# A change to a kernel

A Trainium2 kernel in raw Bass. Each change is traced through the code before it is run; then its result is given, and at the end why.

## The inputs

From the reference program:

~~~python
D_MODEL = 1024
BATCH = 1
SEQ = 512
DEPTH = 2
CHUNK = 128
A_GROUPS = 4
A_GROUP_DIM = 128
A_WIDTH = A_GROUPS * A_GROUP_DIM
DIL_WINDOWS = (128, 512, 2048)
DIL_RATES = (1, 4, 16)
N_DIL = 3
B_HEADS = 8
B_HEAD_DIM = 64
B_WIDTH = B_HEADS * B_HEAD_DIM
ROPE_DIM = B_HEAD_DIM // 4
ROPE_THETA = 500000.0
C_WIDTH = 512
C_KERNEL = 31
D_WIDTH = 512
D_KERNEL = 3
D_FF = -(-8 * D_MODEL // (3 * 256)) * 256
EPS = 1e-6
NEG_INF = -1e30
AB_IN = 2 * A_WIDTH + 3 * N_DIL * B_HEADS * B_HEAD_DIM
AB_OUT = A_WIDTH + B_WIDTH
CD_IN = 2 * C_WIDTH + 3 * D_WIDTH
CD_OUT = C_WIDTH + D_WIDTH
N_AB = (DEPTH + 1) // 2
N_CD = DEPTH // 2
kernel_name = 'hybrid_gmlp_dilattn_conformer_shortconv'
_drawn_inputs = setup_inputs
def setup_inputs(seed: int = 0) -> dict:
    key = jax.random.key(seed)
    ks = jax.random.split(key, 24)
    f32 = jnp.float32
    def nrm(k, shape, scale):
        return jax.random.normal(k, shape, f32) * scale
    def gain(k, shape):
        return 1.0 + 0.05 * jax.random.normal(k, shape, f32)
    return {
        'x': jax.random.normal(ks[0], (BATCH, SEQ, D_MODEL), f32),
        'ab_norm_g': gain(ks[1], (N_AB, D_MODEL)),
        'ab_w_in': nrm(ks[2], (N_AB, D_MODEL, AB_IN), D_MODEL ** -0.5),
        'sgu_norm_g': gain(ks[3], (N_AB, A_WIDTH)),
        'sgu_norm_b': nrm(ks[4], (N_AB, A_WIDTH), 0.02),
        'sgu_w': nrm(ks[5], (N_AB, A_GROUPS, CHUNK, CHUNK), 0.5 * CHUNK ** -0.5),
        'sgu_bias': gain(ks[6], (N_AB, A_GROUPS, CHUNK)),
        'q_norm_g': gain(ks[7], (N_AB, N_DIL, B_HEAD_DIM)),
        'k_norm_g': gain(ks[8], (N_AB, N_DIL, B_HEAD_DIM)),
        'ab_w_out': nrm(ks[9], (N_AB, AB_OUT, D_MODEL), AB_OUT ** -0.5),
        'cd_norm_g': gain(ks[10], (N_CD, D_MODEL)),
        'cd_w_in': nrm(ks[11], (N_CD, D_MODEL, CD_IN), D_MODEL ** -0.5),
        'conv_c_w': nrm(ks[12], (N_CD, C_KERNEL, C_WIDTH), C_KERNEL ** -0.5),
        'conv_c_b': nrm(ks[13], (N_CD, C_WIDTH), 0.02),
        'c_ln_g': gain(ks[14], (N_CD, C_WIDTH)),
        'c_ln_b': nrm(ks[15], (N_CD, C_WIDTH), 0.02),
        'conv_d_w': nrm(ks[16], (N_CD, D_KERNEL, D_WIDTH), D_KERNEL ** -0.5),
        'cd_w_out': nrm(ks[17], (N_CD, CD_OUT, D_MODEL), CD_OUT ** -0.5),
        'ffn_norm_g': gain(ks[18], (DEPTH, D_MODEL)),
        'ffn_w_gate': nrm(ks[19], (DEPTH, D_MODEL, D_FF), D_MODEL ** -0.5),
        'ffn_w_up': nrm(ks[20], (DEPTH, D_MODEL, D_FF), D_MODEL ** -0.5),
        'ffn_w_down': nrm(ks[21], (DEPTH, D_FF, D_MODEL), D_FF ** -0.5),
    }
def setup_inputs(seed=0):
    import zlib
    import numpy as np
    out = dict(_drawn_inputs(seed))
    spreads = {}
    factors = {'sgu_norm_g': 5.646,
     'sgu_norm_b': 26.966,
     'q_norm_g': 8.0,
     'k_norm_g': 8.0,
     'conv_c_b': 4.637,
     'c_ln_g': 3.362,
     'c_ln_b': 8.0,
     'sgu_bias': 3.072}
    for name, (base, spread) in spreads.items():
        noise = np.random.default_rng([zlib.crc32(name.encode()), seed]).standard_normal(out[name].shape)
        drawn = base * np.exp(spread * noise) if base else spread * noise
        out[name] = __import__('jax').numpy.asarray(drawn.astype(out[name].dtype))
    for name, factor in factors.items():
        out[name] = (out[name] * factor).astype(out[name].dtype)
    return out
~~~

## The kernel

This version passes the check below. Parts that the changes do not touch are left out, as marked.

~~~python
from contextlib import ExitStack
import concourse.bass as bass
from concourse import mybir
F32 = mybir.dt.float32
F32R = mybir.dt.float32r
I32 = mybir.dt.int32
ALU = mybir.AluOpType
ACT = mybir.ActivationFunctionType
P = 128
HEAD = 64
T = 512
D = 1024
KD = D // P
FF = 2816
NF = FF // P
TB = T // P
HALF = NF // 2
PAIRS = 4
NB_SLOTS = 9
A_SLOTS = 8
AB_SLOTS = A_SLOTS + NB_SLOTS * PAIRS + NB_SLOTS
GU_SLOTS = 2 * NF
DN_SLOTS = 2 * KD
CD_SLOTS = 20
CDO_SLOTS = 8
C_TAPS = 31
D_TAPS = 3
PRODS = 8
KEYS = T + 2 * P
EPS = 1e-6
MAGIC = 1597463007.0
BIG = 3.0e38
S_PAIR = A_SLOTS
S_FFN0 = AB_SLOTS
S_DN0 = S_FFN0 + GU_SLOTS
S_CD = S_DN0 + DN_SLOTS
S_FFN1 = S_CD + CD_SLOTS + CDO_SLOTS
S_DN1 = S_FFN1 + GU_SLOTS
V_QK = 0
V_AB, V_F0, V_CD, V_F1 = 6, 14, 22, 30
V_CW = 38
V_CB = V_CW + 4 * C_TAPS
V_LG = V_CB + 4
V_LB = V_LG + 4
V_DW = V_LB + 4
V_SG = V_DW + 4 * D_TAPS
V_SB = V_SG + 4
V_N = V_SB + 4
C_ID = 0
C_HM = 128
C_1024 = 130
C_512 = 131
C_AVG = 132
C_ONES = C_AVG + 128
C_N = C_ONES + 128
MISC = 2
SC = 3
PT = 5
WSUM = 5
OB = 7
STAT, BC = 7, 6
def build(nc, x_cls, x_nat, w_ab, w_dn0, w_cd, w_dn1, vecs_d, consts_d, sgu_bias_d, sguw_d, masks_d, rope_d, out):
    with ExitStack() as ctx:
        def alloc(c, name, shape, dt=F32):
            return c.enter_context(nc.sbuf_tensor(name, shape, dt))
        def sem(name):
            return ctx.enter_context(nc.semaphore(name))
# ... lines 68 to 76 left out
        vecs = alloc(ctx, "vecs", [P, V_N])
# ... lines 78 to 89 left out
        with ExitStack() as ab:
# ... lines 91 to 96 left out
            wide = alloc(ab, "wide", [P, 2 * T])
            with ExitStack() as a:
                vg = alloc(a, "vg", [P, 4, T])
                gate_bias = alloc(a, "gate_bias", [P, 4, P])
                u = alloc(a, "u", [P, 4, T])
                sguw = alloc(a, "sguw", [P, 4, P])
                sgu_bias = alloc(a, "sgu_bias", [P, 4, P])
                ln_scale = alloc(a, "ln_scale", [P, TB])
                ln_shift = alloc(a, "ln_shift", [P, TB])
                bn = alloc(a, "bn", [P, TB, 6])
                mv = alloc(a, "mv", [P, TB, 2])
            with ExitStack() as b:
                sm = alloc(b, "sm", [P, KEYS])
                prob = alloc(b, "prob", [P, KEYS])
                prob_t = alloc(b, "prob_t", [P, KEYS])
                v_cur = alloc(b, "v_cur", [P, 3, TB, P])
                mask_3 = alloc(b, "mask_3", [P, KEYS])
                masks_012 = alloc(b, "masks_012", [P, TB - 1, KEYS])
                masks = [masks_012[:, 0, :], masks_012[:, 1, :], masks_012[:, 2, :], mask_3[:]]
        with ExitStack() as ffn:
            h_hi = alloc(ffn, "h_hi", [P, NF, T], F32R)
            h_lo = alloc(ffn, "h_lo", [P, NF, T], F32R)
            g_act = alloc(ffn, "g_act", [P, 2, T])
        with ExitStack() as cd:
            ccat_hi = alloc(cd, "ccat_hi", [P, KD, T], F32R)
            ccat_lo = alloc(cd, "ccat_lo", [P, KD, T], F32R)
            c_in = alloc(cd, "c_in", [P, 4, T])
            c_acc = alloc(cd, "c_acc", [P, 4, T])
            c_gate = alloc(cd, "c_gate", [P, 2, T])
            c_sig = alloc(cd, "c_sig", [P, 2, T])
            d_y = alloc(cd, "d_y", [P, 2, T])
# ... lines 128 to 131 left out
        ps = ctx.enter_context(nc.psum_tensor("ps", [P, 8, T], F32))
# ... lines 133 to 137 left out
        masks_loaded = [sem(f"masks_loaded_{r}") for r in range(TB)]
# ... lines 139 to 145 left out
        a_lin, gelu_done, sguw_masked, vt_ready, ln_ready, mix_ready, cat_f, cat_h, cat_l = (
            sem(n) for n in ("a_lin", "gelu_done", "sguw_masked", "vt_ready", "ln_ready", "mix_ready",
                             "cat_f", "cat_h", "cat_l"))
        qkv_used, qk_cur_ready = sem("qkv_used"), sem("qk_cur_ready")
        scores_ready, scores_used, exp_done, probs_ready, pt_ready, pt_out, pv_done = (
            sem(n) for n in ("scores_ready", "scores_used", "exp_done", "probs_ready", "pt_ready", "pt_out",
                             "pv_done"))
        misc_ready, misc_used, rq_ready = sem("misc_ready"), sem("misc_used"), sem("rq_ready")
        out_ready, out_used = sem("out_ready"), sem("out_used")
        up_used, lin_ready, silu_done, h_f, h_h, h_ready, dn_used = (
            sem(n) for n in ("up_used", "lin_ready", "silu_done", "h_f", "h_h", "h_ready", "dn_used"))
        cd_used, cgate_act, ccat_h, ccat_l, mean_ready, xc_ready = (
            sem(n) for n in ("cd_used", "cgate_act", "ccat_h", "ccat_l", "mean_ready", "xc_ready"))
        dz_ready = sem("dz_ready")
        ln_factors, wsum_ready, sgu_bias_ready = sem("ln_factors"), sem("wsum_ready"), sem("sgu_bias_ready")
        tap0_done = sem("tap0_done")
        conv = [sem(f"conv_{i}") for i in range(4)]
        c_ready, prod_ready, prod_added = sem("c_ready"), sem("prod_ready"), sem("prod_added")
        cn_ready, csilu_done, cdo_ready, stored = (
            sem(n) for n in ("cn_ready", "csilu_done", "cdo_ready", "stored"))
        def raw_ab(s):
            return raw[:, (s % 3) * KD * P:(s % 3 + 1) * KD * P]
        def raw_late(q, tiles):
            return raw[:, (q % 4) * HALF * P:((q % 4) * HALF + tiles) * P]
        def hi_lo_ab(s):
            o = (s % 3) * 16 * P
            return split[:, o:o + KD * P], split[:, o + KD * P:o + 2 * KD * P]
        def hi_lo_late(q, tiles):
            o = (q % 2) * 22 * P
            return split[:, o:o + tiles * P], split[:, o + tiles * P:o + 2 * tiles * P]
        def natural(ap):
            return ap.rearrange("p (i r) -> p r i", r=TB)
        def classes(ap):
            return ap.rearrange("p (r i) -> p r i", r=TB)
        block = ctx.enter_context(nc.Block())
        @block.sync
        def _(sp):
            def load(dst, src, s_):
                sp.dma_start(dst, src).then_inc(s_, 16)
            def slot(dram, index, dst, s_):
                load(dst, dram[index, :, :] if isinstance(index, int) else
                     dram[bass.ds(index, 1), :, :].rearrange("a p n -> p (a n)"), s_)
# ... lines 188 to 193 left out
                    slot(w_ab, s, raw_ab(s), raw3[s])
            load(consts[:], consts_d, const_loaded)
            load(sguw[:], sguw_d, a_loaded)
            load(sgu_bias[:], sgu_bias_d, a_loaded)
            load(rope[:], rope_d, rope_loaded)
            def ring_of_three(i):
                for b in range(3):
                    sp.wait_ge(lo_ready, 3 * i + (b - 2))
                    slot(w_ab, 3 * i + b, raw_ab(b), raw3[b])
            with sp.Fori(1, 5) as i:
                ring_of_three(i)
            sp.wait_ge(mix_ready, 4)
            for r in range(TB - 1):
                load(masks[r], masks_d[:, r, :], masks_loaded[r])
            ring_of_three(5)
            ring_of_three(6)
            sp.wait_ge(cat_l, 4)
            load(masks[TB - 1], masks_d[:, TB - 1, :], masks_loaded[TB - 1])
            sp.wait_ge(xg_ready, KD)
            sp.wait_ge(sq_used, KD)
            load(xres[:], x_nat, xnat_loaded)
            with sp.Fori(7, 17) as i:
                ring_of_three(i)
            for s in (51, 52):
                sp.wait_ge(lo_ready, s - 2)
                slot(w_ab, s, raw_ab(s), raw3[s % 3])
            def phase(dram, start, n, tiles, at, skip=0):
                with sp.Fori(skip, n // 4) as i:
                    for b in range(4):
                        sp.wait_ge(lo_ready, 4 * i + (start + b - 3))
                        slot(dram, 4 * i + (at + b), raw_late(b, tiles), raw4[b])
# ... lines 225 to 235 left out
            sp.wait_ge(stored, 16 * KD)
        @block.gpsimd
        def _(pool):
            def lo_part(s, src, hi_lo):
                hi, lo = hi_lo
                pool.wait_ge(hi_ready, s + 1)
                pool.tensor_tensor(lo, src, hi.bitcast(F32), ALU.subtract).then_inc(lo_ready, 1)
            for s in range(3):
                lo_part(s, raw_ab(s), hi_lo_ab(s))
            pool.wait_ge(a_loaded, 32)
            pool.affine_select(out=sguw[:], in_=sguw[:], compare_op=ALU.is_ge, fill=0.0, base=0,
                               pattern=[[0, 4], [1, P]], channel_multiplier=-1).then_inc(sguw_masked, 1)
            with pool.Fori(1, 17) as i:
                for b in range(3):
                    lo_part(3 * i + b, raw_ab(b), hi_lo_ab(b))
            for s in (51, 52):
                lo_part(s, raw_ab(s), hi_lo_ab(s))
            def lo_phase(start, n, tiles):
                with pool.Fori(0, n // 4) as i:
                    for b in range(4):
                        lo_part(4 * i + (start + b), raw_late(b, tiles), hi_lo_late(b, tiles))
            lo_phase(S_FFN0, GU_SLOTS, KD)
            lo_phase(S_DN0, DN_SLOTS, HALF)
            p = 0
            def add_product():
                nonlocal p
                i, d = POOL_TAPS[p]
                p += 1
                pool.wait_ge(prod_ready, p)
                if p > 1:
                    pool.wait_ge(prod_added, p - 1)
                if p == C_TAPS:
                    pool.wait_ge(conv[1], TILE1_TAPS)
                if p == 1:
                    pool.wait_ge(tap0_done, 1)
                pool.tensor_tensor(c_acc[:, i, d:T], c_acc[:, i, d:T], prods[:, (p - 1) % PRODS, 0:T - d], ALU.add)\
                    .then_inc(prod_added, 1)
# ... lines 273 to 280 left out
        def _(act):
            def hi_late(s, q, tiles, fills):
                act.wait_ge(raw4[q % 4], fills)
                act.wait_ge(slot_done, s - 1)
                act.activation(hi_lo_late(q, tiles)[0], raw_late(q, tiles), ACT.Copy).then_inc(hi_ready, 1)
            def x_hi(k, col):
                gain = vecs[:, col + k:col + k + 1]
                act.activation(xg_hi[:, k, :], xres[:, k, :], ACT.Identity, scale=gain).then_inc(xh_ready, 1)
            def x_square(k, h, m):
                if m >= 2:
                    act.wait_ge(sq_used, m - 1)
                act.activation(sq_buf[:, h, :], xres[:, k, :], ACT.Square).then_inc(sq_ready, 1)
            def first_hi(s):
                act.wait_ge(raw3[s], 16)
                act.activation(hi_lo_ab(s)[0], raw_ab(s), ACT.Copy).then_inc(hi_ready, 1)
            first_hi(0)
            act.wait_ge(vecs_loaded, 16)
# ... lines 298 to 304 left out
            def gelu(j):
                act.wait_ge(a_lin, j + 1)
                dst = vg[:, j, :] if j < 4 else u[:, j - 4, :]
                act.activation(natural(dst), classes(tmp[:, j % 2, :]), ACT.Gelu).then_inc(gelu_done, 1)
            for j in range(A_SLOTS):
                s = j + 2
                act.wait_ge(raw3[s % 3], 16 * (s // 3 + 1))
                if s >= 3:
                    act.wait_ge(slot_done, s - 2)
                act.activation(hi_lo_ab(s)[0], raw_ab(s), ACT.Copy).then_inc(hi_ready, 1)
                if j >= 2:
                    gelu(j - 2)
            gelu(A_SLOTS - 2)
            def attention_softmax(j, n):
                act.wait_ge(scores_used, n + 1)
                act.activation(prob[:], sm[:], ACT.Exp, bias=nmax[:, j % 2:j % 2 + 1], scale=-1.0,
                               accum_out=den[:, j % 2:j % 2 + 1]).then_inc(exp_done, 1)
            def probs_out(j, n):
                act.wait_ge(pt_ready, n + 1)
                if j:
                    act.wait_ge(pv_done, n)
                act.activation(prob_t[:], probsT, ACT.Copy).then_inc(pt_out, 1)
            def concat_hi(index, f_count, src):
                act.wait_ge(cat_f, f_count)
                act.activation(cat_hi[:, index, :] if isinstance(index, int) else
                               cat_hi[:, bass.ds(index, 1), :].rearrange("p a t -> p (a t)"),
                               src, ACT.Copy).then_inc(cat_h, 1)
            def pair_stage(st, attn, proj=True):
                for j in range(NB_SLOTS):
                    n = 8 * (st - 1) + j
                    s = S_PAIR + 9 * st + j
                    if attn and j >= 1:
                        probs_out(j - 1, n - 1)
                    if attn and j < 8:
                        attention_softmax(j, n)
                    if not (isinstance(st, int) and s + 2 >= AB_SLOTS):
                        act.wait_ge(raw3[(j + 1) % 3], 16 * (3 * st + (S_PAIR + j + 2) // 3 + 1))
                        act.wait_ge(slot_done, s)
                        act.activation(hi_lo_ab(j + 1)[0], raw_ab(j + 1), ACT.Copy).then_inc(hi_ready, 1)
                    if not attn and j == 0:
                        gelu(A_SLOTS - 1)
                    if not attn and j == 2:
                        for c in range(TB):
                            act.wait_ge(ln_factors, 2)
                            act.activation(vg[:, c, :], ps[:, SC + c, :], ACT.Identity, scale=ln_scale[:, c:c + 1],
                                           bias=ln_shift[:, c:c + 1]).then_inc(ln_ready, 1)
                    if not attn:
                        for g in GATED_AT.get(j - 1, ()):
                            concat_hi(g, g + 1, vg[:, g, :])
                    if proj:
                        act.wait_ge(slot_done, s + 1)
                        bank = MISC if attn and j == 8 else j % 2
                        if j < 6:
                            if attn:
                                act.wait_ge(qk_cur_ready, 6 * st)
                            act.activation(qk_next[:, j, :], ps[:, bank, :], ACT.Copy)
                            if j >= 2:
                                act.wait_ge(misc_ready, misc_squares(st, j // 2 - 1, j % 2, attn) + 1)
                            elif attn:
                                act.wait_ge(misc_ready, misc_base(st, attn))
                            else:
                                act.wait_ge(sq_used, KD)
                            act.activation(sq_buf[:, j % 2, :], ps[:, bank, :], ACT.Square).then_inc(qkv_used, 1)
                        else:
                            if j == 6 and attn:
                                act.wait_ge(misc_ready, misc_base(st, attn) + 3)
                            act.activation(v_raw[:, j - 6, :], ps[:, bank, :], ACT.Copy).then_inc(qkv_used, 1)
                if attn:
                    concat_hi(st + 3, 4 + st, tmp[:, 0, :])
# ... lines 374 to 384 left out
            def gate_up(s0, q0, f0, next_tiles):
                hi_late(s0 + 2, 2, KD, 16 * (q0 // 4 + 1))
                def body(i, last, first=False):
                    for h in range(2):
                        f = 2 * i + (f0 + h)
                        for e in range(2):
# ... lines 391 to 393 left out
                            if e == (1 if first and h == 0 else 0):
# ... lines 395 to 397 left out
                                dst = h_hi[:, f - f0, :] if isinstance(i, int) else \
                                    h_hi[:, bass.ds(2 * i + h, 1), :].rearrange("p a t -> p (a t)")
                                act.activation(dst, g_act[:, 1, :], ACT.Copy).then_inc(h_h, 1)
                n = GU_SLOTS // 4
                body(0, False, first=True)
# ... lines 403 to 406 left out
                def body(i, last):
                    for b in range(3, 7):
                        tiles = HALF if b == 3 or not last else KD
                        if b == 3 or not last or col is not None:
                            hi_late(4 * i + (s1 + b), b % 4, tiles, 16 * (i + (q1 // 4 + b // 4 + 1)))
                        if col is not None and b in (3, 5):
                            n = 2 * i + (b - 3) // 2
                            act.wait_ge(dn_used, n + 1)
                            x_hi(n, col)
                            x_square(n, (b - 3) // 2, n + m0)
                        if last and b == 5:
                            break
# ... lines 419 to 425 left out
            def first_tap(i):
                w = V_CW + i * C_TAPS + C_TAPS - 1
                act.wait_ge(c_ready, i + 1)
                act.activation(c_acc[:, i, :], c_in[:, i, :], ACT.Identity, scale=vecs[:, w:w + 1],
                               bias=vecs[:, V_CB + i:V_CB + i + 1]).then_inc(tap0_done, 1)
            def pool_tap():
                p = products[0]
                if p == len(POOL_TAPS):
                    return
                i, d = POOL_TAPS[p]
                w = V_CW + i * C_TAPS + C_TAPS - 1 - d
                if p >= PRODS:
                    act.wait_ge(prod_added, p - PRODS + 1)
                act.activation(prods[:, p % PRODS, :], c_in[:, i, :], ACT.Identity, scale=vecs[:, w:w + 1])\
                    .then_inc(prod_ready, 1)
                products[0] += 1
            for q in range(CD_SLOTS + CDO_SLOTS):
# ... lines 443 to 471 left out
                if q == 22:
                    for i in range(4):
                        act.wait_ge(cn_ready, i + 1)
                        act.activation(c_in[:, i, :], c_acc[:, i, :], ACT.Silu, scale=vecs[:, V_LG + i:V_LG + i + 1],
                                       bias=vecs[:, V_LB + i:V_LB + i + 1]).then_inc(csilu_done, 1)
                        act.wait_ge(csilu_done, i + 1)
                        act.activation(ccat_hi[:, i, :], c_in[:, i, :], ACT.Copy).then_inc(ccat_h, 1)
# ... lines 479 to 482 left out
        def _(pe):
            def passes(out_, hi, lo, t, m_hi, m_lo, first, last):
                w_hi, w_lo = hi[:, t * P:(t + 1) * P], lo[:, t * P:(t + 1) * P]
                pe.matmul(out_, w_hi, m_hi, start=first, stop=False)
                pe.matmul(out_, w_hi, m_lo, start=False, stop=False)
                return pe.matmul(out_, w_lo, m_hi, start=False, stop=last)
            def project(s, hi_lo, bank, act_hi, act_lo, kts=range(KD), ready=None):
                pe.wait_ge(lo_ready, s + 1)
                for t, k in enumerate(kts):
                    if ready is not None:
                        pe.wait_ge(ready[0], ready[1] + k + 1)
                    last = passes(ps[:, bank, :], *hi_lo, t, act_hi[:, k, :], act_lo[:, k, :], t == 0,
                                  t == len(kts) - 1)
                last.then_inc(slot_done, 1)
            def norm_sums(which, mean_col):
                pe.wait_ge(sq_used, (8, 16, 24, 28, 36)[which - 1])
                for r in range(TB):
                    last = pe.matmul(ps[:, STAT, r:r + 1], sq_acc[:, r * P:(r + 1) * P],
                                     consts[:, mean_col:mean_col + 1], start=True, stop=True)
                last.then_inc(stat_ready, 1)
            def norm_spread(which):
                pe.wait_ge(rstd_tok, which)
                for r in range(TB):
                    last = pe.transpose(ps[:, BC, r * P:(r + 1) * P],
                                        rstd_t[:, r:r + 1].to_broadcast([P, P]), ident)
                last.then_inc(bc_ready, 1)
# ... lines 509 to 521 left out
            def score(j, n):
                h, r = divmod(j, TB)
                rows_ = slice(64 * h, 64 * h + 64)
                cls = slice(r * P, (r + 1) * P)
                if j:
                    pe.wait_ge(scores_used, n)
                pe.matmul(scores[:, 0:T], qk_cur[rows_, 0, cls], qk_cur[rows_, 1, :], start=True, stop=True)
                pe.matmul(scores[:, T:T + P], qk_cur[rows_, 2, cls], qk_cur[rows_, 3, cls], start=True, stop=True)
                pe.matmul(scores[:, T + P:KEYS], qk_cur[rows_, 4, cls], qk_cur[rows_, 5, cls], start=True, stop=True)\
                    .then_inc(scores_ready, 1)
            def turn(n):
                pe.wait_ge(probs_ready, n + 1)
                for c in range(KEYS // P):
                    last = pe.transpose(probsT[:, c * P:(c + 1) * P], prob[:, c * P:(c + 1) * P], ident)
                last.then_inc(pt_ready, 1)
            def weigh(j, n):
                h, r = divmod(j, TB)
                pe.wait_ge(pt_out, n + 1)
                blocks = [(0, c) for c in range(TB)] + [(1, r), (2, r)]
                for c, (g, blk) in enumerate(blocks):
                    last = pe.matmul(ps[64 * h:64 * h + 64, OB, r * P:(r + 1) * P],
                                     v_cur[:, g, blk, 64 * h:64 * h + 64], prob_t[:, c * P:(c + 1) * P],
                                     start=(c == 0), stop=(c == len(blocks) - 1))
                last.then_inc(pv_done, 1)
            def misc_done_before(k):
                pe.wait_ge(misc_used, k)
            def misc_free(k, attn):
                if attn or k >= 2:
                    misc_done_before(k if attn else k - 1)
            def turn_v(g, st, k):
                misc_done_before(k)
                if g == 0:
                    pe.wait_ge(qkv_used, 9 * st)
                for r in range(TB):
                    last = pe.transpose(ps[:, MISC, r * P:(r + 1) * P], v_raw[:, g, r * P:(r + 1) * P], ident)
                last.then_inc(misc_ready, 1)
            def turn_squares(b, t, st, attn):
                k = misc_squares(st, b, t, attn)
                misc_free(k, attn)
                pe.wait_ge(qkv_used, 9 * st + (2 * b + t + 1))
                for r in range(TB):
                    last = pe.transpose(ps[:, misc_bank(t, attn), r * P:(r + 1) * P],
                                        sq_buf[:, t, r * P:(r + 1) * P], ident)
                last.then_inc(misc_ready, 1)
            def head_spread(b, t, st, attn):
                misc_free(misc_squares(st, b, t, attn) + 2, attn)
                pe.wait_ge(rq_ready, 3 * st + b + 1)
                for r in range(TB):
                    c = (t * TB + r) * 2
                    last = pe.transpose(ps[:, misc_bank(t, attn), r * P:(r + 1) * P],
                                        wide[:, c * 64:(c + 2) * 64], ident)
                last.then_inc(misc_ready, 1)
            def pair_stage(st, attn, proj=True):
                base = misc_base(st, attn)
                nv = 3 if attn else 0
                for j in range(NB_SLOTS):
                    n = 8 * (st - 1) + j
                    s = S_PAIR + 9 * st + j
                    if attn and j < 8:
                        if j == 0:
                            pe.wait_ge(qk_cur_ready, 6 * st)
                            pe.wait_ge(cat_f, 4)
                        score(j, n)
                    if attn and j >= 1:
                        turn(n - 1)
                    if attn and j == 0:
                        turn_v(0, st, base)
                    if attn and j == 1:
                        turn_v(2, st, base + 2)
                    if proj:
                        if attn and j in (2, 4, 6):
                            turn_squares(j // 2 - 1, 1, st, attn)
                        if attn and j in (3, 5, 7):
                            head_spread((j - 3) // 2, 1, st, attn)
                        if attn and j == 8:
                            misc_done_before(base + nv + 12)
                        elif j >= 2:
# ... lines 599 to 639 left out
                    if attn and j >= 1:
                        if j == 1:
                            pe.wait_ge(misc_used, base + 3)
                            pe.wait_ge(cat_f, 3 + st)
                        weigh(j - 1, n - 1)
            pair_stage(0, False)
# ... lines 646 to 649 left out
            pe.wait_ge(lo_ready, s + 1)
            pe.wait_ge(cat_l, 8)
            hi, lo = hi_lo_ab(s)
            for n in range(KD):
# ... lines 654 to 657 left out
                def body(i, first):
                    for b in range(4):
                        if not first:
                            pe.wait_ge(up_used if b % 2 else lin_ready, 2 * i + (f0 + b // 2 - 1))
                        elif b == 0:
                            pe.wait_ge(*((out_used, 2 * KD) if which == 2 else (cd_used, CD_SLOTS + 2 * CDO_SLOTS)))
                        project(4 * i + (s0 + b), hi_lo_late(b, KD), b, xg_hi, xg_lo,
                                ready=(xg_ready, xg_base[which]) if first and b == 0 else None)
                        if first and b == 1:
                            norm_sums(norm_index[which], C_1024)
                        if first and b == 2:
                            norm_spread(norm_index[which])
# ... lines 670 to 729 left out
            def channel_mean():
                for i in range(1, 4):
                    pe.wait_ge(conv[i], DVE_TAPS[i])
                pe.wait_ge(prod_added, len(POOL_TAPS))
                for i in range(4):
                    last = pe.matmul(ps[:, BC, :], consts[:, C_AVG:C_AVG + P], c_acc[:, i, :], start=(i == 0),
                                     stop=(i == 3))
                last.then_inc(mean_ready, 1)
# ... lines 738 to 749 left out
        def _(v):
            order = [0, 0]
            def link(ins, fence=True):
                order[1] += 1
                ins.then_inc(dve, 1)
                if fence:
                    v.wait_ge(dve, order[0] + order[1])
            def gate():
                link(v.memset(gate_cell[:], 0.0), fence=False)
            def rsqrt(n):
                m, y, t, h = (z[:, 0:n] for z in (st_m, st_y, st_t, st_h))
                link(v.tensor_scalar(t.bitcast(I32), m.bitcast(I32), 1, None, ALU.logical_shift_right), fence=False)
                link(v.tensor_scalar(h, m, -0.5, None, ALU.mult))
                link(v.tensor_scalar(y.bitcast(I32), t.bitcast(I32), -1.0, MAGIC, ALU.mult, ALU.add))
                for _ in range(3):
                    link(v.tensor_tensor(t, y, y, ALU.mult))
                    link(v.tensor_tensor(t, t, h, ALU.mult))
                    link(v.scalar_tensor_tensor(out=y, in0=t, scalar=1.5, in1=y, op0=ALU.add, op1=ALU.mult))
            def x_lo(k, col, count):
                gain = vecs[:, col + k:col + k + 1]
                v.wait_ge(xh_ready, count)
                v.scalar_tensor_tensor(out=xg_lo[:, k, :], in0=xres[:, k, :], scalar=gain,
                                       in1=xg_hi[:, k, :].bitcast(F32), op0=ALU.mult, op1=ALU.subtract)\
                    .then_inc(xg_ready, 1)
            def norm_finish(which, spread=True):
                v.wait_ge(stat_ready, which)
                link(v.tensor_scalar(st_m[:, 0:TB], ps[:, STAT, 0:TB], EPS, None, ALU.add))
                rsqrt(TB)
                v.tensor_copy(rstd_t[:], st_y[:, 0:TB]).then_inc(rstd_tok, 1)
                if spread:
                    v.wait_ge(bc_ready, which)
                    v.tensor_copy(rstd_b[:], ps[:, BC, :]).then_inc(rstd_ready, 1)
                    v.wait_ge(rstd_ready, rstd_count[which])
            rstd_count = {1: 1, 2: 2, 3: 3, 5: 4}
            def add_square(h, m, restart=False):
                v.wait_ge(sq_ready, m + 1)
                if restart:
                    v.tensor_copy(sq_acc[:], sq_buf[:, h, :]).then_inc(sq_used, 1)
                else:
                    v.wait_ge(sq_used, m)
                    v.tensor_tensor(sq_acc[:], sq_acc[:], sq_buf[:, h, :], ALU.add).then_inc(sq_used, 1)
            def scaled(dst, bank):
                return v.tensor_tensor(dst, ps[:, bank, :], rstd_b[:], ALU.mult)
# ... lines 793 to 806 left out
            for g in range(4):
                v.scalar_tensor_tensor(out=gate_bias[:, g, :], in0=ps[:, WSUM, g * P:(g + 1) * P],
                                       scalar=vecs[:, V_SB + g:V_SB + g + 1], in1=sgu_bias[:, g, :],
                                       op0=ALU.mult, op1=ALU.add).then_inc(sgu_bias_ready, 1)
            v.wait_ge(sgu_bias_ready, 4)
            def scores_to_softmax(j, n):
                v.wait_ge(masks_loaded[j % TB], 16)
                v.wait_ge(scores_ready, n + 1)
                gate()
                v.tensor_tensor_reduce(out=sm[:], in0=scores, in1=masks[j % TB], scale=-0.125, scalar=BIG,
                                       op0=ALU.add, op1=ALU.min, accum_out=nmax[:, j % 2:j % 2 + 1])\
                    .then_inc(scores_used, 1)
            def normalise(j, n):
                v.wait_ge(exp_done, n + 1)
                link(v.reciprocal(rden[:, j % 2:j % 2 + 1], den[:, j % 2:j % 2 + 1]))
                v.tensor_scalar(prob[:], prob[:], rden[:, j % 2:j % 2 + 1], None, ALU.mult).then_inc(probs_ready, 1)
            def v_out(g, k):
                v.wait_ge(misc_ready, k + 1)
                v.tensor_tensor(v_cur[:, g, :, :], ps[:, MISC, :].rearrange("p (r c) -> p r c", r=TB),
                                rstd_t[:, :].unsqueeze(2).to_broadcast([P, TB, P]), ALU.mult).then_inc(misc_used, 1)
            def sum_squares(b, t, st, attn):
                k = misc_squares(st, b, t, attn)
                v.wait_ge(misc_ready, k + 1)
                v.tensor_reduce(st_m[:, 8 * t:8 * t + 8],
                                ps[:, misc_bank(t, attn), :].rearrange("p (r h d) -> p (r h) d", r=TB, h=2),
                                mybir.AxisListType.X, ALU.add).then_inc(misc_used, 1)
            def head_factors(b, st, attn):
                v.wait_ge(misc_used, misc_squares(st, b, 1, attn) + 1)
# ... lines 835 to 846 left out
            def head_scale(b, t, st, attn):
                tile_ = 2 * b + t
                k = misc_squares(st, b, t, attn) + 2
                v.wait_ge(misc_ready, k + 1)
                v.scalar_tensor_tensor(out=qk_next[:, tile_, :], in0=qk_next[:, tile_, :],
                                       scalar=vecs[:, V_QK + tile_:V_QK + tile_ + 1],
                                       in1=ps[:, misc_bank(t, attn), :],
                                       op0=ALU.mult, op1=ALU.mult).then_inc(misc_used, 1)
                v.wait_ge(misc_used, k + 1)
            half_turn = [i + 8 if i < 8 else i - 8 if i < 16 else i for i in range(32)]
            def rotate(b):
                both = qk_next[:, 2 * b:2 * b + 2, :]
                v.wait_ge(dve, order[0] + order[1])
                gate()
                link(v.stream_shuffle(tmp[:], both, half_turn), fence=False)
                link(v.tensor_tensor(both, both, rope[:, 0:1, :].to_broadcast([P, 2, T]), ALU.mult), fence=False)
                v.wait_ge(dve, order[0] + (order[1] - 1))
                link(v.tensor_tensor(tmp[:], tmp[:], rope[:, 1:2, :].to_broadcast([P, 2, T]), ALU.mult))
                link(v.tensor_tensor(both, both, tmp[:], ALU.add))
            def attention_out(st):
                v.wait_ge(pv_done, 8 * st)
                v.tensor_copy(natural(tmp[:, 0, :]), classes(ps[:, OB, :])).then_inc(cat_f, 1)
                v.wait_ge(cat_h, 4 + st)
                dyn = (slice(None), bass.ds(st + 3, 1), slice(None))
                if isinstance(st, int):
                    hi, lo = cat_hi[:, st + 3, :], cat_lo[:, st + 3, :]
                else:
                    hi, lo = (z[dyn].rearrange("p a t -> p (a t)") for z in (cat_hi, cat_lo))
                v.tensor_tensor(lo, tmp[:, 0, :], hi.bitcast(F32), ALU.subtract).then_inc(cat_l, 1)
                v.wait_ge(cat_l, 4 + st)
            def pair_stage(st, attn, proj=True):
                base = misc_base(st, attn)
                nv = 3 if attn else 0
                for j in range(NB_SLOTS):
                    n = 8 * (st - 1) + j
                    if attn and j < 8:
                        scores_to_softmax(j, n)
                    if attn and j == 0:
                        v_out(0, base)
                    if attn and j == 1:
                        v_out(2, base + 2)
                    if proj and not attn and j == 0:
                        gmlp_norm()
                    if proj and attn:
                        if j in (2, 4, 6):
                            sum_squares(j // 2 - 1, 1, st, attn)
                            head_factors(j // 2 - 1, st, attn)
                        if j in (3, 5, 7):
                            head_scale((j - 3) // 2, 1, st, attn)
                        if j < 8:
                            normalise(j, n)
                        if j in (3, 5, 7):
                            rotate((j - 3) // 2)
                        if j == 0:
                            v_out(1, base + 1)
                        if j in (1, 3, 5):
                            sum_squares(j // 2, 0, st, attn)
                        if j in (2, 4, 6):
                            head_scale(j // 2 - 1, 0, st, attn)
                    elif attn:
                        if j < 8:
                            normalise(j, n)
                        if j == 0:
                            v_out(1, base + 1)
                    else:
                        if j in (2, 4, 6):
                            for t in range(2):
                                sum_squares(j // 2 - 1, t, st, attn)
                            head_factors(j // 2 - 1, st, attn)
                        if j in (3, 5, 7):
                            for t in range(2):
                                head_scale((j - 3) // 2, t, st, attn)
                            rotate((j - 3) // 2)
                    if not attn:
                        for g in GATED_AT.get(j, ()):
                            gmlp_gate(g)
                        for g in GATED_AT.get(j - 1, ()):
                            gmlp_lo(g)
                    if not proj and j < 8:
                        v.wait_ge(slot_done, S_PAIR + 9 * st + j + 1)
                        if j == 0:
                            v.wait_ge(xnat_loaded, 16)
                        v.tensor_tensor(xres[:, j, :], xres[:, j, :], ps[:, j % 2, :], ALU.add).then_inc(out_used, 1)
                if proj:
                    for b in range(3):
                        v.tensor_copy(qk_cur[:, 2 * b:2 * b + 2, :], qk_next[:, 2 * b:2 * b + 2, :])\
                            .then_inc(qk_cur_ready, 2)
                if attn:
                    attention_out(st)
            def gmlp_norm():
                v.wait_ge(vt_ready, 4)
                v.wait_ge(gelu_done, A_SLOTS)
                for c in range(TB):
                    link(v.bn_stats(bn[:, c, :], ps[:, SC + c, :]), fence=(c == TB - 1))
                for c in range(TB):
                    link(v.bn_aggr(mv[:, c, :], bn[:, c, :]), fence=(c == TB - 1))
                link(v.tensor_scalar(st_m[:, 0:TB], mv[:, :, 1], EPS, None, ALU.add))
                rsqrt(TB)
                v.tensor_copy(ln_scale[:], st_y[:, 0:TB]).then_inc(ln_factors, 1)
                v.scalar_tensor_tensor(out=ln_shift[:], in0=mv[:, :, 0], scalar=-1.0, in1=st_y[:, 0:TB],
                                       op0=ALU.mult, op1=ALU.mult).then_inc(ln_factors, 1)
            def gmlp_gate(g):
                v.wait_ge(mix_ready, 4)
                v.wait_ge(gelu_done, A_SLOTS)
                dst = vg[:, g, :]
                bias = gate_bias[:, g:g + 1, :].to_broadcast([P, TB, P])
                link(v.scalar_tensor_tensor(out=dst.rearrange("p (c t) -> p c t", c=TB),
                                            in0=ps[:, SC + g, :].rearrange("p (c t) -> p c t", c=TB),
                                            scalar=vecs[:, V_SG + g:V_SG + g + 1], in1=bias, op0=ALU.mult,
                                            op1=ALU.add))
                v.tensor_tensor(dst, dst, u[:, g, :], ALU.mult).then_inc(cat_f, 1)
            def gmlp_lo(g):
                v.wait_ge(cat_h, g + 1)
                v.tensor_tensor(cat_lo[:, g, :], vg[:, g, :], cat_hi[:, g, :].bitcast(F32), ALU.subtract)\
                    .then_inc(cat_l, 1)
            v.wait_ge(rope_loaded, 16)
            pair_stage(0, False)
            start = order[1]
            per = LOOP_STEPS
            with v.Fori(1, PAIRS) as st:
                order[0], order[1] = (st - 1) * per + start, 0
                pair_stage(st, True)
                assert order[1] == per, order[1]
            order[0], order[1] = 0, start + 3 * per
            pair_stage(PAIRS, True, proj=False)
            for n in range(KD):
                v.wait_ge(*((out_ready, n + 1) if n < KD - 1 else (slot_done, AB_SLOTS)))
                v.tensor_tensor(xres[:, n, :], xres[:, n, :], ps[:, n % 3, :], ALU.add).then_inc(out_used, 1)
                if n >= 1:
                    x_lo(n - 1, V_F0, KD + n)
# ... lines 977 to 979 left out
            def gate_up(s0, f0):
                with v.Fori(0, NF // 2) as i:
                    for h in range(2):
# ... lines 983 to 988 left out
                        v.wait_ge(silu_done, f + 1)
                        v.tensor_tensor(g_act[:, 1, :], g_act[:, 0, :], tmp[:, 1, :], ALU.mult).then_inc(h_f, 1)
                        v.wait_ge(h_h, f + 1)
                        hi, lo = (z[:, bass.ds(2 * i + h, 1), :].rearrange("p a t -> p (a t)") for z in (h_hi, h_lo))
                        v.tensor_tensor(lo, g_act[:, 1, :], hi.bitcast(F32), ALU.subtract).then_inc(h_ready, 1)
            def down(s1, n0, col=None, m0=0):
                for n in range(KD):
                    v.wait_ge(slot_done, s1 + 2 * n + 2)
                    v.tensor_tensor(xres[:, n, :], xres[:, n, :], ps[:, 4 + n % 2, :], ALU.add).then_inc(dn_used, 1)
                    if col is not None:
                        x_lo(n, col, m0 + n + 1)
                        add_square(n % 2, m0 + n, restart=(n == 0))
# ... lines 1001 to 1006 left out
            def conv_steps(count, ready):
                while count and any(taps[i] < DVE_TAPS[i] for i in range(1, ready)):
# ... lines 1009 to 1019 left out
                    v.scalar_tensor_tensor(out=c_acc[:, i, d:T], in0=c_in[:, i, 0:T - d], scalar=vecs[:, w:w + 1],
                                           in1=c_acc[:, i, d:T], op0=ALU.mult, op1=ALU.add).then_inc(conv[i], 1)
                    count -= 1
            for i in range(4):
# ... lines 1024 to 1031 left out
                v.wait_ge(cgate_act, i + 1)
                v.tensor_tensor(c_in[:, i, :], tmp[:, i % 2, :], c_sig[:, i % 2, :], ALU.mult).then_inc(c_ready, 1)
                v.wait_ge(c_ready, i + 1)
                conv_steps(CONV_EARLY[2] if i >= 1 else 0, i + 1)
            link(v.tensor_tensor(rstd_sq[:], rstd_b[:], rstd_b[:], ALU.mult))
            for i in range(4):
                b = 8 + 3 * i
                y, z = d_y[:, i % 2, :], d_z[:, i % 2, :]
                v.wait_ge(slot_done, S_CD + b + 1)
                v.tensor_tensor(tmp[:, 0, :], ps[:, b % 6, :], rstd_sq[:], ALU.mult).then_inc(cd_used, 1)
                conv_steps(CONV_STEP[i], 4)
                v.wait_ge(slot_done, S_CD + b + 2)
                v.wait_ge(cd_used, b + 1)
                v.tensor_tensor(y, tmp[:, 0, :], ps[:, (b + 1) % 6, :], ALU.mult).then_inc(cd_used, 1)
                conv_steps(CONV_STEP[i], 4)
                v.wait_ge(dz_ready, i + 1)
# ... lines 1048 to 1054 left out
                v.wait_ge(slot_done, S_CD + b + 3)
                v.tensor_tensor(d_out[:, i % 2, :], z, ps[:, (b + 2) % 6, :], ALU.mult).then_inc(cd_used, 1)
                conv_steps(CONV_STEP[i] if i < 3 else 0, 4)
                v.wait_ge(ccat_h, i + 1)
                v.tensor_tensor(ccat_lo[:, 4 + i, :], d_out[:, i % 2, :], ccat_hi[:, 4 + i, :].bitcast(F32),
                                ALU.subtract).then_inc(ccat_l, 1)
            e = CD_SLOTS
            def add_out(m):
                nonlocal e
                for n in range(2):
                    if n == 0:
                        v.wait_ge(cdo_ready, m + 1)
                    else:
                        v.wait_ge(slot_done, S_CD + CD_SLOTS + m + 1)
                    t = 2 * (m % 4) + n
                    v.tensor_tensor(xres[:, t, :], xres[:, t, :], ps[:, e % 6, :], ALU.add).then_inc(cd_used, 1)
                    e += 1
            conv_steps(3 * C_TAPS, 4)
            add_out(0)
            v.wait_ge(mean_ready, 1)
            for i in range(4):
                v.tensor_tensor(c_acc[:, i, :], c_acc[:, i, :], ps[:, BC, :], ALU.subtract).then_inc(xc_ready, 1)
            for i in range(4):
                add_square(i % 2, 3 * KD + i, restart=(i == 0))
# ... lines 1079 to 1100 left out
POOL_TAPS = [(0, d) for d in range(1, C_TAPS)] + [(1, d) for d in range(TILE1_TAPS + 1, C_TAPS)]
POOL_START = 4
DVE_TAPS = (0, TILE1_TAPS, C_TAPS - 1, C_TAPS - 1)
LOOP_STEPS = 8 * 2 + 3 * (3 + 12 + 5)
GATED_AT = {4: (0,), 5: (1, 2), 6: (3,)}
CONV_EARLY = (6, 2, 4)
CONV_STEP = (5, 5, 5, 5)
def misc_bank(t, attn):
    return MISC if attn or t == 0 else OB
def misc_base(st, attn):
    return 12 + 15 * (st - 1) if attn else 0
def misc_squares(st, b, t, attn):
    return misc_base(st, attn) + (3 if attn else 0) + 4 * b + t
def _tiles(w, cols, rows):
    import numpy as np
    return np.concatenate([w[k * 128:(k + 1) * 128, c:c + 128] for k, c in zip(rows, cols)], axis=1)
def kernel(**inputs):
# ... lines 1118 to 1124 left out
    def slot(w, c, ks=k8):
        return _tiles(w, [c] * len(ks), ks)
# ... lines 1127 to 1138 left out
    def gate_up(layer):
        r = []
        for t in range(NF):
            r += [slot(a["ffn_w_gate"][layer], 128 * t), slot(a["ffn_w_up"][layer], 128 * t)]
        return r
    def down(layer):
        w = a["ffn_w_down"][layer]
        return np.stack([slot(w, 128 * n, list(range(HALF * h, HALF * h + HALF))) for n in range(8) for h in range(2)])
# ... lines 1147 to 1160 left out
    def cols(vec):
        return vec.reshape(-1, 128).T
# ... lines 1163 to 1166 left out
    def taps(w):
        return w.T.reshape(4, 128, w.shape[0]).transpose(1, 0, 2).reshape(128, -1)
    vecs = np.concatenate(qk + [cols(a["ab_norm_g"][0]), cols(a["ffn_norm_g"][0]), cols(a["cd_norm_g"][0]),
                                cols(a["ffn_norm_g"][1]), taps(a["conv_c_w"][0]), cols(a["conv_c_b"][0]),
                                cols(a["c_ln_g"][0]), cols(a["c_ln_b"][0]), taps(a["conv_d_w"][0]),
                           cols(a["sgu_norm_g"][0]), cols(a["sgu_norm_b"][0])], axis=1)
# ... lines 1173 to 1183 left out
    masks = np.zeros((128, 4, KEYS), f)
# ... lines 1185 to 1204 left out
    for name in arrays:
        arrays[name] = np.ascontiguousarray(arrays[name])
        args.append(nc.dram_tensor(name, arrays[name].shape, _mybir.dt.float32, kind="ExternalInput").ap())
    out = nc.dram_tensor("out", [KD, 128, T], _mybir.dt.float32, kind="ExternalOutput").ap()
# ... lines 1209 to 1213 left out
~~~

## The check

Each version is built for the chip and then run in the instruction-level simulator with its race detector on. The run must end, and the outputs must be finite and agree with the reference within bounds. A version can fail by a data race, a semaphore race, a deadlock, NaN or inf, wrong values, a read of memory that it has not written, or a refusal by the build. The simulator fills memory that was never written with NaN and refuses most reads of bytes that still belong to an earlier tile.

## Change 1, to the kernel above

~~~diff
--- before.py
+++ after.py
@@ -106,13 +106,13 @@
                 bn = alloc(a, "bn", [P, TB, 6])
                 mv = alloc(a, "mv", [P, TB, 2])
             with ExitStack() as b:
+                masks_23 = alloc(b, "masks_23", [P, 2, KEYS])
+                prob_t = alloc(b, "prob_t", [P, KEYS])
+                prob = alloc(b, "prob", [P, KEYS])
                 sm = alloc(b, "sm", [P, KEYS])
-                prob = alloc(b, "prob", [P, KEYS])
-                prob_t = alloc(b, "prob_t", [P, KEYS])
                 v_cur = alloc(b, "v_cur", [P, 3, TB, P])
-                mask_3 = alloc(b, "mask_3", [P, KEYS])
-                masks_012 = alloc(b, "masks_012", [P, TB - 1, KEYS])
-                masks = [masks_012[:, 0, :], masks_012[:, 1, :], masks_012[:, 2, :], mask_3[:]]
+                masks_01 = alloc(b, "masks_01", [P, 2, KEYS])
+                masks = [masks_01[:, 0, :], masks_01[:, 1, :], masks_23[:, 0, :], masks_23[:, 1, :]]
         with ExitStack() as ffn:
             h_hi = alloc(ffn, "h_hi", [P, NF, T], F32R)
             h_lo = alloc(ffn, "h_lo", [P, NF, T], F32R)
@@ -157,6 +157,7 @@
         cd_used, cgate_act, ccat_h, ccat_l, mean_ready, xc_ready = (
             sem(n) for n in ("cd_used", "cgate_act", "ccat_h", "ccat_l", "mean_ready", "xc_ready"))
         dz_ready = sem("dz_ready")
+        gate_ready = sem("gate_ready")
         ln_factors, wsum_ready, sgu_bias_ready = sem("ln_factors"), sem("wsum_ready"), sem("sgu_bias_ready")
         tap0_done = sem("tap0_done")
         conv = [sem(f"conv_{i}") for i in range(4)]
@@ -203,12 +204,13 @@
             with sp.Fori(1, 5) as i:
                 ring_of_three(i)
             sp.wait_ge(mix_ready, 4)
-            for r in range(TB - 1):
+            for r in (0, 1):
                 load(masks[r], masks_d[:, r, :], masks_loaded[r])
             ring_of_three(5)
             ring_of_three(6)
             sp.wait_ge(cat_l, 4)
-            load(masks[TB - 1], masks_d[:, TB - 1, :], masks_loaded[TB - 1])
+            for r in (2, 3):
+                load(masks[r], masks_d[:, r, :], masks_loaded[r])
             sp.wait_ge(xg_ready, KD)
             sp.wait_ge(sq_used, KD)
             load(xres[:], x_nat, xnat_loaded)
@@ -245,7 +247,19 @@
             pool.wait_ge(a_loaded, 32)
             pool.affine_select(out=sguw[:], in_=sguw[:], compare_op=ALU.is_ge, fill=0.0, base=0,
                                pattern=[[0, 4], [1, P]], channel_multiplier=-1).then_inc(sguw_masked, 1)
-            with pool.Fori(1, 17) as i:
+            with pool.Fori(1, 5) as i:
+                for b in range(3):
+                    lo_part(3 * i + b, raw_ab(b), hi_lo_ab(b))
+            for s in range(15, 21):
+                lo_part(s, raw_ab(s), hi_lo_ab(s))
+                for g in GATED_AT.get(s - S_PAIR - 3, ()):
+                    pool.wait_ge(gate_ready, g + 1)
+                    pool.tensor_tensor(vg[:, g, :], vg[:, g, :], u[:, g, :], ALU.mult).then_inc(cat_f, 1)
+                for g in GATED_AT.get(s - S_PAIR - 4, ()):
+                    pool.wait_ge(cat_h, g + 1)
+                    pool.tensor_tensor(cat_lo[:, g, :], vg[:, g, :], cat_hi[:, g, :].bitcast(F32), ALU.subtract)\
+                        .then_inc(cat_l, 1)
+            with pool.Fori(7, 17) as i:
                 for b in range(3):
                     lo_part(3 * i + b, raw_ab(b), hi_lo_ab(b))
             for s in (51, 52):
@@ -349,7 +363,7 @@
                             act.activation(vg[:, c, :], ps[:, SC + c, :], ACT.Identity, scale=ln_scale[:, c:c + 1],
                                            bias=ln_shift[:, c:c + 1]).then_inc(ln_ready, 1)
                     if not attn:
-                        for g in GATED_AT.get(j - 1, ()):
+                        for g in GATED_AT.get(j - 2, ()):
                             concat_hi(g, g + 1, vg[:, g, :])
                     if proj:
                         act.wait_ge(slot_done, s + 1)
@@ -583,6 +597,8 @@
                             pe.wait_ge(cat_f, 4)
                         score(j, n)
                     if attn and j >= 1:
+                        if j == 1:
+                            pe.wait_ge(cat_l, 4)
                         turn(n - 1)
                     if attn and j == 0:
                         turn_v(0, st, base)
@@ -920,8 +936,6 @@
                     if not attn:
                         for g in GATED_AT.get(j, ()):
                             gmlp_gate(g)
-                        for g in GATED_AT.get(j - 1, ()):
-                            gmlp_lo(g)
                     if not proj and j < 8:
                         v.wait_ge(slot_done, S_PAIR + 9 * st + j + 1)
                         if j == 0:
@@ -950,15 +964,10 @@
                 v.wait_ge(gelu_done, A_SLOTS)
                 dst = vg[:, g, :]
                 bias = gate_bias[:, g:g + 1, :].to_broadcast([P, TB, P])
-                link(v.scalar_tensor_tensor(out=dst.rearrange("p (c t) -> p c t", c=TB),
-                                            in0=ps[:, SC + g, :].rearrange("p (c t) -> p c t", c=TB),
-                                            scalar=vecs[:, V_SG + g:V_SG + g + 1], in1=bias, op0=ALU.mult,
-                                            op1=ALU.add))
-                v.tensor_tensor(dst, dst, u[:, g, :], ALU.mult).then_inc(cat_f, 1)
-            def gmlp_lo(g):
-                v.wait_ge(cat_h, g + 1)
-                v.tensor_tensor(cat_lo[:, g, :], vg[:, g, :], cat_hi[:, g, :].bitcast(F32), ALU.subtract)\
-                    .then_inc(cat_l, 1)
+                v.scalar_tensor_tensor(out=dst.rearrange("p (c t) -> p c t", c=TB),
+                                       in0=ps[:, SC + g, :].rearrange("p (c t) -> p c t", c=TB),
+                                       scalar=vecs[:, V_SG + g:V_SG + g + 1], in1=bias, op0=ALU.mult,
+                                       op1=ALU.add).then_inc(gate_ready, 1)
             v.wait_ge(rope_loaded, 16)
             pair_stage(0, False)
             start = order[1]
~~~

### Trace

1. Hunks in the diff's order.
- Allocation: stack `b` becomes `masks_23`, `prob_t`, `prob`, `sm`, `v_cur`, `masks_01`, and `masks` is re-indexed.
- New semaphore `gate_ready`.
- SP: masks 0 and 1 load after `mix_ready` 4, masks 2 and 3 after `cat_l` 4.
- Pool: loop `Fori(1, 17)` splits into 1..4, slots 15..20 unrolled, 7..16. The unrolled part gains the multiply by `u` (`cat_f`) and the low part (`cat_l`).
- ACT: `concat_hi` of group g moves from `j - 1` to `j - 2`.
- PE: `pe.wait_ge(cat_l, 4)` before `turn` at j = 1.
- DVE: `gmlp_lo` calls go; `gmlp_gate` keeps one instruction, without `link`, incrementing `gate_ready`.

2. Byte map, relative to the common base of stacks `a` and `b`.
- Stack `a`: vg 0-8192 (2048 per group), gate_bias 8192-10240, u 10240-18432, sguw 18432-20480, sgu_bias 20480-22528, then ln_scale, ln_shift, bn, mv to 22720.
- New stack `b` (KEYS row 3072 B): masks_23 0-6144, prob_t 6144-9216, prob 9216-12288, sm 12288-15360, v_cur 15360-21504, masks_01 21504-27648.
- The old `b` also ended at 27648, so space does not grow.
- New overlaps: masks_23 on vg 0..2; prob_t on vg 3 and half of gate_bias; prob on the rest of gate_bias and u 0; sm on u 1 and half of u 2; v_cur on the rest of u, sguw and half of sgu_bias; masks_01 on the rest.

3. Can the masks_01 DMA hit live data? It is issued after `sp.wait_ge(mix_ready, 4)`. sgu_bias was read before `v.wait_ge(sgu_bias_ready, 4)`, ahead of `gmlp_norm` on DVE. bn and mv are read before `ln_factors` 2, and ln_scale and ln_shift by ACT before `ln_ready`. The mix lines are left out; the mix consumes what `ln_ready` announces, and the old masks_012 covered these same bytes behind the same wait. The new range is a subset of the old one.

4. Can the masks_23 DMA overwrite vg 0..2 early? vg[g] is written by DVE (`gate_ready`), multiplied by Pool (`cat_f`), read by ACT (`cat_h`), then read by Pool's subtraction, which waits `cat_h, g + 1` and increments `cat_l`. Four completions give 4, so the last reader of each group has finished. `sp.wait_ge(cat_l, 4)` closes it.

5. prob_t against vg 3: who holds ACT back? `probs_out(0, 0)` waits `pt_ready` 1. That comes from `turn(0)`, now behind `pe.wait_ge(cat_l, 4)`. Without this line Pool's read of vg 3 would be open, since `cat_f` 4 does not cover the subtraction. With it, the chain is Pool read, `cat_l`, PE, `pt_ready`, ACT. The gate_bias half was last read by DVE before `gate_ready` 4, which feeds `cat_f` 4.

6. prob, sm and v_cur against u: does anything order Pool's reads of u before those writes? PE at st = 1, j = 0 waits `cat_f, 4` before `score`. All four Pool multiplies are then complete. DVE writes sm after `scores_ready` 1, ACT writes prob after `scores_used` 1, and DVE writes v_cur in `v_out(0, base)`, after its `scores_ready` wait. For sguw under v_cur, DVE waited `mix_ready` 4 in `gmlp_gate`, and PE matmuls complete in program order by the Trainium skill's TensorE page. The sgu_bias half was read by DVE itself and waited for.

7. PSUM: banks 3..6 hold the mix. DVE reads bank SC+g in `gmlp_gate`, then `gate_ready` → Pool → `cat_f` 4 → PE `score` into banks 3 and 4, and later `turn` into 5 and 6. No PE write can meet the reads. Pool touches only vg, u, cat_hi and cat_lo, all SBUF; the Trainium skill bars GPSIMD from PSUM, and nothing here breaks that.

8. Does Pool's serial order deadlock with ACT? `GATED_AT.get(s - 11)` gives multiplies at s = 15 (g 0), 16 (1, 2), 17 (3). `get(s - 12)` gives low parts at s = 16 (0), 17 (1, 2), 18 (3). Pool runs lo15, mul0, lo16, mul1, mul2, low0, lo17, mul3, low1, low2, lo18, low3, lo19, lo20.
- ACT at slot j issues the high part of slot j + 10 first. j = 5 gives 15; j = 6 gives 16, then concat 0; j = 7 gives 17, then concat 1, 2; j = 8 gives 18, then concat 3.
- concat 0 needs mul0: lo15 has its input from j = 5, and `gate_ready` 1 comes from DVE j = 4.
- concat 1 and 2 need lo16 (given at j = 6) and `gate_ready` 3 from DVE j = 5. low0 needs `cat_h` 1, given at j = 6.
- concat 3 needs lo17 (input at j = 7, ahead of concat 1, 2) and `gate_ready` 4 from DVE j = 6. low1 and low2 need `cat_h` 3, given at j = 7. low3 needs `cat_h` 4, after hi18.
Every need points backward.

9. Does a gate on DVE depend on a projection that Pool now delays? Slot 16 (PE j = 8) needs lo16, behind mul0, behind the gates of DVE j = 4. In the code before, ACT consumed `cat_f` 1 at j = 5, before evacuating that slot, so DVE's j = 4 work cannot need later ACT evacuations. Slot 17 is PE st = 1, j = 0; lo17 sits behind the gates of DVE j = 5, which completed before ACT's j = 6 evacuation. PE's extra j ≥ 2 work is left out, but this ordering bounds what it may require.

10. SP: rings 5 and 6 wait at most `lo_ready` 18, that is lo17. Then `cat_l` 4 needs slot 18's load, issued in ring 6 at b = 0. The masks precede ring 7, and DVE first needs mask 2 at st = 1, j = 2. `turn(0)` needs `cat_l` 4, which depends on no mask. No cycle appears.

11. Could a wait be met by other increments? Pool alone makes the first four of `cat_f` and of `cat_l`. DVE's fifth comes in `attention_out(1)` after `pv_done` 8, behind PE's `cat_f` 4 and `cat_l` 4 waits. SP's `cat_l` wait is also ordered before, since DVE consumed masks 2 and 3. ACT's `cat_f` 5 and PE's `cat_l` 8 keep their totals. `lo_ready` still counts one per slot: 3..14, 15..20, 21..50, 51, 52.

12. Removed `link`: four `dve` counts vanish from stage 0. `start = order[1]` is taken afterwards, so later thresholds shift with it; LOOP_STEPS covers only attention stages. Did the old fence protect a neighbour? `rotate` ends with fenced links, and `head_scale` waits `misc_used` for itself. `head_factors` is partly left out, but its results leave by `rq_ready`. The four gates write separate groups.

13. Pool's own hazard: the Trainium skill's GPSIMD page warns that consecutive Pool instructions are no barrier across cores. low g reads vg[g] on the same partitions, and `cat_h` g+1 follows ACT's `cat_f` wait, so the multiply had completed anyway. u's writer is covered because DVE waits `gelu_done, A_SLOTS` before `gate_ready`. The float32r output of Pool's subtraction has the same form as `lo_part`. Values are unchanged: scale plus bias, times u, then the high and low parts.

14. Later aliasing: the FFN buffers cover part of the same region. `h_lo` writes follow DVE's `h_f`, after all mask, sm and `pv_done` uses; Pool's reads were finished by `cat_l` 4.

15. Weighing: no fault was found. The riskiest new access is ACT's write of prob_t over vg 3 while Pool may still read it; `pe.wait_ge(cat_l, 4)` before `turn(n - 1)` closes it. What remains uncertain is the left-out PE lines around the mix. The forecast is a pass.

Verdict before the run: it passes the check (chance of passing: 88 in 100).

### Result

The version passed the check.

## Why change 1 passed

A near version failed with a data race:

~~~text
RaceCondition: Single-core race (core 0)
WRITE(sm) without proper synchronization with prior op READ(vg) which is Pool instruction #30, but this WRITE is only synchronized with Pool instructions through #29.
Prior Instruction I-426 :  PL TensorTensor wait:S[cat_h]>=2 out=[dt.float32r@cat_lo_set+512:[[4096, 128], [1, 512]]] in=[dt.float32@vg_set+512:[[2048, 128], [1, 512]], dt.float32@cat_hi_set+512:[[4096, 128], [1, 512]]] op=AluOpType.subtract  update:S[cat_l]++1
[cut]
~~~

From that version to this one:

~~~diff
--- before.py
+++ after.py
@@ -107,11 +107,11 @@
                 mv = alloc(a, "mv", [P, TB, 2])
             with ExitStack() as b:
+                masks_23 = alloc(b, "masks_23", [P, 2, KEYS])
+                prob_t = alloc(b, "prob_t", [P, KEYS])
+                prob = alloc(b, "prob", [P, KEYS])
                 sm = alloc(b, "sm", [P, KEYS])
-                prob = alloc(b, "prob", [P, KEYS])
-                prob_t = alloc(b, "prob_t", [P, KEYS])
                 v_cur = alloc(b, "v_cur", [P, 3, TB, P])
-                mask_3 = alloc(b, "mask_3", [P, KEYS])
-                masks_012 = alloc(b, "masks_012", [P, TB - 1, KEYS])
-                masks = [masks_012[:, 0, :], masks_012[:, 1, :], masks_012[:, 2, :], mask_3[:]]
+                masks_01 = alloc(b, "masks_01", [P, 2, KEYS])
+                masks = [masks_01[:, 0, :], masks_01[:, 1, :], masks_23[:, 0, :], masks_23[:, 1, :]]
         with ExitStack() as ffn:
             h_hi = alloc(ffn, "h_hi", [P, NF, T], F32R)
@@ -205,10 +205,11 @@
                 ring_of_three(i)
             sp.wait_ge(mix_ready, 4)
-            for r in range(TB - 1):
+            for r in (0, 1):
                 load(masks[r], masks_d[:, r, :], masks_loaded[r])
             ring_of_three(5)
             ring_of_three(6)
             sp.wait_ge(cat_l, 4)
-            load(masks[TB - 1], masks_d[:, TB - 1, :], masks_loaded[TB - 1])
+            for r in (2, 3):
+                load(masks[r], masks_d[:, r, :], masks_loaded[r])
             sp.wait_ge(xg_ready, KD)
             sp.wait_ge(sq_used, KD)
@@ -597,4 +598,6 @@
                         score(j, n)
                     if attn and j >= 1:
+                        if j == 1:
+                            pe.wait_ge(cat_l, 4)
                         turn(n - 1)
                     if attn and j == 0:
~~~

The riskiest spot is the memory that stack `b` reuses from `vg`. Pool now does the low-part subtraction, in the order mul3, low1, low2, lo18, low3. PE's `pe.wait_ge(cat_f, 4)` before `score` therefore covers Pool only through mul3.

The near version kept `sm` first, at bytes 0 to 3072, over `vg` 0 and half of `vg` 1. DVE writes `sm` after `scores_ready`, so it was ordered only by `cat_f` 4. The message fits: instruction #30 waits `cat_h` 2 and reads `vg_set+512`, which is low1; ordering reached #29, which by this count is mul3.

In the passing version `sm` lies at 12288 to 15360, over `u` 1 and half of `u` 2, whose last readers are the multiplies that `cat_f` 4 counts. Only `masks_23` and `prob_t` still cover `vg`. The loads into `masks_23` follow `sp.wait_ge(cat_l, 4)`. `prob_t` is written after `pt_ready`, which follows PE's new `pe.wait_ge(cat_l, 4)`.

In the original kernel DVE ran `gmlp_lo` itself, before its own first write of `sm`.

The rule, from code and message: a wait on increments that compute instructions carry orders the instructions whose completions it counts and, as the message's "through #29" shows, the compute instructions ahead of them on the same engine, but none behind them. Removing just the PE wait: not run.

The trace in hindsight. Step 5 decided it: `cat_f` 4 does not cover the subtraction, and the PE wait on `cat_l` closes `prob_t` over `vg` 3. Steps 4 and 6 close the masks and `sm`. Recounted: the byte map (stack `a` to 22720, `b` to 27648), the Pool order, the ACT slots and the `lo_ready` ranges all hold. Step 3 leans on the left-out mix lines, step 9 on left-out PE lines, step 12 on the partly left-out `head_factors`, and step 14 on left-out gate-and-up lines. The run settles the doubt about these for the simulator, not for the chip.

To carry over. When the last read of a buffer moves to another engine, recheck every later tensor that reuses those bytes: its writer must be ordered after the completion of that last read, not only after an earlier step on the same engine.
